# A change to a kernel

A Trainium2 kernel in Tile. Each change is traced through the code before it is run; then its result is given, and at the end why.

## The inputs

From the reference program:

~~~python
D_MODEL = 1024
BATCH = 1
SEQ = 1024
DEPTH = 1
HEAD_DIM = 64
MLA_HEADS = 8
MLA_Q_RANK = 256
MLA_KV_RANK = 128
MLA_NOPE_DIM = 64
MLA_ROPE_DIM = 32
MLA_V_DIM = HEAD_DIM
ROPE_THETA = 10000.0
DIL_HEADS = 8
DIL_PAIRS = ((128, 1), (512, 4), (2048, 16))
DIL_BLOCK = 128
DIL_WIDTH = DIL_HEADS * HEAD_DIM
MLA_WIDTH = MLA_HEADS * MLA_V_DIM
MIX_WIDTH = MLA_WIDTH + DIL_WIDTH
IN_SPLITS = (MLA_Q_RANK, MLA_KV_RANK, MLA_ROPE_DIM, DIL_WIDTH, DIL_WIDTH, DIL_WIDTH)
IN_WIDTH = sum(IN_SPLITS)
D_FF = 2816
CONV_WIDTH = 3
Q_BLOCK = 128
DN_ALPHA = (2.0 * DEPTH) ** 0.25
DN_BETA = (8.0 * DEPTH) ** -0.25
LN_EPS = 1e-5
RMS_EPS = 1e-6
kernel_name = "hybrid_mla_dilated_swa_convffn_deepnorm"
_drawn_inputs = setup_inputs
def setup_inputs(seed: int = 0) -> dict:
    key = jax.random.key(seed)
    ks = jax.random.split(key, 17)
    f32 = jnp.float32
    x = jax.random.normal(ks[0], (BATCH, SEQ, D_MODEL), f32)
    col_scale = jnp.concatenate([jnp.ones((IN_WIDTH - DIL_WIDTH,), f32),
                                 jnp.full((DIL_WIDTH,), DN_BETA, f32)])
    w_in = jax.random.normal(ks[1], (D_MODEL, IN_WIDTH), f32) * D_MODEL ** -0.5 * col_scale
    g_cq = 1.0 + 0.02 * jax.random.normal(ks[2], (MLA_Q_RANK,), f32)
    g_ckv = 1.0 + 0.02 * jax.random.normal(ks[3], (MLA_KV_RANK,), f32)
    w_uq = jax.random.normal(ks[4], (MLA_Q_RANK, MLA_HEADS, MLA_NOPE_DIM + MLA_ROPE_DIM), f32) * MLA_Q_RANK ** -0.5
    w_uk = jax.random.normal(ks[5], (MLA_KV_RANK, MLA_HEADS, MLA_NOPE_DIM), f32) * MLA_KV_RANK ** -0.5
    w_uv = jax.random.normal(ks[6], (MLA_KV_RANK, MLA_HEADS, MLA_V_DIM), f32) * MLA_KV_RANK ** -0.5 * DN_BETA
    w_o = jax.random.normal(ks[7], (MIX_WIDTH, D_MODEL), f32) * MIX_WIDTH ** -0.5 * DN_BETA
    ln1_g = 1.0 + 0.02 * jax.random.normal(ks[8], (D_MODEL,), f32)
    ln1_b = 0.02 * jax.random.normal(ks[9], (D_MODEL,), f32)
    w_up = jax.random.normal(ks[10], (D_MODEL, 2 * D_FF), f32) * D_MODEL ** -0.5 * DN_BETA
    conv_w = jax.random.normal(ks[11], (CONV_WIDTH, 2 * D_FF), f32) * CONV_WIDTH ** -0.5
    conv_b = 0.01 * jax.random.normal(ks[12], (2 * D_FF,), f32)
    w_down = jax.random.normal(ks[13], (D_FF, D_MODEL), f32) * D_FF ** -0.5 * DN_BETA
    ln2_g = 1.0 + 0.02 * jax.random.normal(ks[14], (D_MODEL,), f32)
    ln2_b = 0.02 * jax.random.normal(ks[15], (D_MODEL,), f32)
    return {"x": x, "w_in": w_in, "g_cq": g_cq, "g_ckv": g_ckv, "w_uq": w_uq,
            "w_uk": w_uk, "w_uv": w_uv, "w_o": w_o, "ln1_g": ln1_g, "ln1_b": ln1_b,
            "w_up": w_up, "conv_w": conv_w, "conv_b": conv_b, "w_down": w_down,
            "ln2_g": ln2_g, "ln2_b": ln2_b}
def setup_inputs(seed=0):
    import zlib
    import numpy as np
    out = dict(_drawn_inputs(seed))
    spreads = {}
    factors = {'g_cq': 8.0,
     'g_ckv': 8.0,
     'ln1_g': 8.418,
     'ln1_b': 8.096,
     'conv_b': 27.479,
     'ln2_g': 23.723,
     'ln2_b': 23.681}
    for name, (base, spread) in spreads.items():
        noise = np.random.default_rng([zlib.crc32(name.encode()), seed]).standard_normal(out[name].shape)
        drawn = base * np.exp(spread * noise) if base else spread * noise
        out[name] = __import__('jax').numpy.asarray(drawn.astype(out[name].dtype))
    for name, factor in factors.items():
        out[name] = (out[name] * factor).astype(out[name].dtype)
    return out
~~~

## The kernel

This version passes the check below.

~~~python
import math
from itertools import islice
from contextlib import ExitStack
import numpy as np
import concourse.bass as bass
from concourse import mybir
F32 = mybir.dt.float32
I32 = mybir.dt.int32
F32R = mybir.dt.float32r
AF = mybir.ActivationFunctionType
ALU = mybir.AluOpType
S = 1024
DM = 1024
NT = S // 128
KT = DM // 128
FF = 2816
NF = FF // 128
HEADS = 8
ALPHA = 2.0 ** 0.25
LN_EPS = 1e-5
RMS_EPS = 1e-6
NEG = -1.0e30
def layer_kernel(tc, xT, xn, wqk, wv, wc, gc, wuq, wuk, wuv, wo, lnv, wup, cw, wdn,
                 ident_d, dtab_d, mask_d, cse_d, cso_d, krt_d, out):
    nc = tc.nc
    ctx = ExitStack()
    with ctx:
        ec = ctx.enter_context
        const = ec(tc.tile_pool(name="const", bufs=1))
        k4 = ec(tc.tile_pool(name="k4", bufs=34))
        rot = ec(tc.tile_pool(name="rot", bufs=2))
        small = ec(tc.tile_pool(name="small", bufs=5))
        ps = ec(tc.tile_pool(name="ps", bufs=1, space=bass.MemoryType.PSUM))
        dram = ec(tc.tile_pool(name="dram", bufs=1, space=bass.MemoryType.DRAM))
        def big(name, shape=(128, 1024), dt=F32):
            return k4.tile(list(shape), dt, tag="k4", name=name)
        def raw(name, shape=(128, 1024)):
            return rot.tile(list(shape), F32, tag="raw", bufs=2, name=name)
        region = {}
        def stage(name):
            if region:
                region["cm"].__exit__(None, None, None)
            region["cm"] = tc.tile_pool(name=name, bufs=2)
            region["pool"] = region["cm"].__enter__()
        def rt(name, tag, bufs=2, shape=(128, 1024), dt=F32):
            return region["pool"].tile(list(shape), dt, tag=tag, bufs=bufs, name=name)
        def tt(name):
            return rt(name, "T")
        def wt_tile(name, shape, dt=F32R):
            return rot.tile(list(shape), dt, tag="w", bufs=4, name=name)
        def quart(name, tag, shape=(128, 256)):
            return small.tile(list(shape), F32, tag=tag, bufs=2, name=name)
        def half(name, tag):
            return rt(name, tag, 2, (128, 512), F32R)
        def pS(name):
            return ps.tile([128, 1024], F32, tag="S", bufs=2, name=name)
        def pT(name):
            return ps.tile([128, 512], F32, tag="T", bufs=2, name=name)
        def pO(name):
            return ps.tile([128, 512], F32, tag="O", bufs=1, name=name)
        def pM(name):
            return ps.tile([128, 512], F32, tag="M", bufs=1, name=name)
        def split(hi, lo, src, eng=nc.vector):
            nc.scalar.activation(hi, src, AF.Copy)
            eng.tensor_tensor(lo, src, hi.bitcast(F32), op=ALU.subtract)
        def load_split(name, src, shape, alloc=wt_tile, eng=nc.vector):
            r = raw(name + "_r", shape)
            nc.sync.dma_start(r, src)
            hi = alloc(name + "_h", shape, dt=F32R)
            lo = alloc(name + "_l", shape, dt=F32R)
            split(hi, lo, r, eng)
            return hi, lo
        def mm3(acc, a, b, first, last):
            nc.tensor.matmul(acc, a[0], b[0], start=first, stop=False)
            nc.tensor.matmul(acc, a[0], b[1], start=False, stop=False)
            nc.tensor.matmul(acc, a[1], b[0], start=False, stop=last)
        def rsqrt(out, v, n, eps):
            x = small.tile([128, n], F32, tag="rx", bufs=2, name="rx")
            y = small.tile([128, n], F32, tag="ry", bufs=2, name="ry")
            t = small.tile([128, n], F32, tag="rt", bufs=2, name="rt")
            nc.vector.tensor_scalar(x, v, eps, None, op0=ALU.add)
            yi = y.bitcast(I32)
            nc.vector.tensor_scalar(yi, x.bitcast(I32), 1, None, op0=ALU.logical_shift_right)
            nc.vector.tensor_scalar(yi, yi, -1.0, float(0x5F3759DF), op0=ALU.mult, op1=ALU.add)
            nc.vector.tensor_scalar(x, x, -0.5, None, op0=ALU.mult)
            for i in range(3):
                nc.vector.tensor_tensor(t, y, y, op=ALU.mult)
                nc.vector.tensor_tensor(t, t, x, op=ALU.mult)
                nc.vector.scalar_tensor_tensor(out if i == 2 else y, t, 1.5, y, op0=ALU.add, op1=ALU.mult)
        ident = const.tile([128, 128], F32, name="ident")
        ones = const.tile([128, 128], F32, name="ones")
        gcs = const.tile([128, 3], F32, name="gcs")
        cws = const.tile([128, 2 * NF, 4], F32, name="cws")
        def load_constants():
            nc.sync.dma_start(ident, ident_d)
            nc.gpsimd.memset(ones, 1.0)
            nc.sync.dma_start(gcs, gc)
            nc.sync.dma_start(cws, cw)
        oT = [dram.tile([2, 8, 128, 256], F32, name=f"oT{j}") for j in range(4)]
        x1d = [dram.tile([128, DM], F32, name=f"x1d{t}") for t in range(NT)]
        class Head:
            def __init__(self, pair, par, ops, table, scale, vt, ready):
                self.ready = ready
                self.pair, self.par, self.ops, self.table, self.scale, self.vt = pair, par, ops, table, scale, vt
                self.P, self.T, self.acc = {}, {}, {}
            def scores(self, qb):
                W = (qb + 1) * 128
                sc = pS("sc")
                n = 1 if W <= 512 else 2
                w = W // n
                ops = self.ops()
                for i, (Q, K) in enumerate(ops):
                    for c in range(n):
                        nc.tensor.matmul(sc[:, c * 512:c * 512 + w], Q[:, qb * 128:qb * 128 + 128],
                                         K[:, c * w:c * w + w], start=(i == 0), stop=(i == len(ops) - 1))
                scv = sc.rearrange("p (a b) -> p a b", a=2)[:, :n, :w]
                tv = self.table()[:, 1024 - W:1024].rearrange("p (a b) -> p a b", a=n)
                m = small.tile([128, 1], F32, tag="m", name="m")
                p = rt("p", f"P{qb}", 1, (128, W))
                pv = p.rearrange("p (a b) -> p a b", a=n)
                nc.vector.tensor_tensor_reduce(out=pv, in0=scv, in1=tv, scale=self.scale(qb), scalar=3.0e38,
                                               op0=ALU.add, op1=ALU.min, accum_out=m)
                den = small.tile([128, 1], F32, tag="den", name="den")
                nc.scalar.activation(p, p, AF.Exp, bias=m, scale=-1.0, accum_out=den)
                rden = small.tile([128, 1], F32, tag="rden", name="rden")
                nc.vector.reciprocal(rden, den)
                nc.gpsimd.tensor_scalar(p, p, rden, 1.0, op0=ALU.mult, op1=ALU.mult)
                self.P[qb] = p
                return len(ops) * n * max(0.107, w / 2370.0)
            def turn(self, j, b):
                T = pT("T")
                n, plan = 0, []
                for kb in (2 * b, 2 * b + 1):
                    qs = [q for q in (2 * j, 2 * j + 1) if q >= kb]
                    plan.append((kb, n, 128 * len(qs)))
                    for q in qs:
                        nc.tensor.transpose(T[:, n:n + 128], self.P[q][:, kb * 128:kb * 128 + 128], ident)
                        n += 128
                ph, pl = half("ph", "ph"), half("pl", "pl")
                split(ph[:, :n], pl[:, :n], T[:, :n])
                self.T[j, b] = ph, pl, plan
                return n / 1170.0
            def mix(self, j, b):
                if b == 0:
                    self.acc[j] = pO("acc")
                acc = self.acc[j]
                ph, pl, plan = self.T.pop((j, b))
                cost = 0.0
                for kb, o, w in plan:
                    dst = acc[:, 256 - w:256]
                    nc.tensor.matmul(dst, self.vt(kb), ph[:, o:o + w], start=(kb == 0), stop=False)
                    nc.tensor.matmul(dst, self.vt(kb), pl[:, o:o + w], start=False, stop=(kb == 2 * j + 1))
                    cost += 0.216
                if b == j:
                    o = quart("o", "o")
                    nc.scalar.activation(o, acc[:, :256], AF.Copy)
                    r = slice(64 * self.par, 64 * self.par + 64)
                    for i in range(2):
                        nc.sync.dma_start(oT[j][i, self.pair, r, :], o[64 * i:64 * i + 64, :])
                return cost
        ORDER = (3, 0, 2, 1)
        def pieces(j):
            t = [("turn", b) for b in range(j + 1)]
            x = [("mix", b) for b in range(j + 1)]
            q = [("scores", 0), ("scores", 1)]
            if j == 0:
                return [t[0], q[0], q[1], x[0]]
            r = [t[0], q[0], t[1], x[0], q[1]]
            for b in range(2, j + 1):
                r += [t[b], x[b - 1]]
            return r + [x[j]]
        def run(gen):
            for _ in gen:
                pass
        def chain(*gens):
            for g in gens:
                yield from g
        def attend(heads, fill_of):
            n = len(heads)
            stream = [(i, j) for i in range(n - 2) for j in ORDER]
            stream += [(n - 2, 3), (n - 2, 0), (n - 1, 3), (n - 2, 2), (n - 1, 2), (n - 2, 1), (n - 1, 0), (n - 1, 1)]
            for q in (0, 1):
                heads[0].scores(2 * stream[0][1] + q)
            credit = 0.0
            for k, (i, j) in enumerate(stream):
                h = heads[i]
                if (i < n - 1 and j == 3) or (i, j) == (n - 2, 2):
                    fill, share, whole = fill_of(i, j)
                nxt = stream[k + 1] if k + 1 < len(stream) else None
                ahead = stream[k + 2] if k + 2 < len(stream) else None
                if ahead and ahead[1] == 3 and whole:
                    run(fill)
                for what, b in pieces(j):
                    if what == "scores":
                        if nxt is None:
                            continue
                        while not heads[nxt[0]].ready():
                            credit -= next(fill)
                        credit += share * heads[nxt[0]].scores(2 * nxt[1] + b)
                    elif what == "turn":
                        credit += share * h.turn(j, b)
                    else:
                        credit += share * h.mix(j, b)
                    while credit > 0:
                        c = next(fill, None)
                        if c is None:
                            credit = 0.0
                        elif c == 0.0:
                            break
                        else:
                            credit -= c
            run(fill)
        dq = {}
        def evac_qk(h, g, acc):
            c = slice(g * 512, g * 512 + 512)
            f = rt("stage", "st", 2, (128, 512))
            nc.scalar.activation(f, acc, AF.Copy)
            for i in range(2):
                if g == 0:
                    dq[h, i] = big(f"d{i}", (128, 1024), F32R)
                t = dq[h, i]
                a, b = slice(64 * i, 64 * i + 64), slice(64 - 64 * i, 128 - 64 * i)
                nc.scalar.activation(t[a, c], f[a, :], AF.Copy)
                nc.vector.tensor_tensor(t[b, c], f[a, :], t[a, c].bitcast(F32), op=ALU.subtract)
        def swap_q(h):
            t = dq[h, 0]
            u = big("dqs", (128, 1024), F32R)
            nc.gpsimd.dma_start(u[0:64, :], t[64:128, :])
            nc.gpsimd.dma_start(u[64:128, :], t[0:64, :])
            dq[h, 2] = u
        xh, xl = [], []
        def load_x(kt, parts=1):
            r = raw("x_r")
            h, l = big("xh", dt=F32R), big("xl", dt=F32R)
            n = S // parts
            for i in range(parts):
                s = slice(i * n, i * n + n)
                nc.sync.dma_start(r[:, s], xT[kt * 128:kt * 128 + 128, s])
                split(h[:, s], l[:, s], r[:, s])
            xh.append(h)
            xl.append(l)
        def x3(kt, s):
            return xh[kt][:, s], xl[kt][:, s]
        def load_slab(i):
            return load_split("wqk", wqk[i], (128, KT, 128))
        def w3(wt, kt):
            return wt[0][:, kt, :], wt[1][:, kt, :]
        def in_qk(h, pacc):
            wt = load_slab(h)
            for g in range(2):
                acc = pacc("acc_qk")
                for kt in range(KT):
                    mm3(acc, w3(wt, kt), x3(kt, slice(g * 512, g * 512 + 512)), kt == 0, kt == KT - 1)
                    if kt % 2:
                        yield 1.3
                evac_qk(h, g, acc)
            swap_q(h)
        vf, vd = [], {}
        def split_v(pr):
            vd[pr] = [big("vd", (128, 4, 2, 128), F32R) for _ in range(2)]
            for i in range(2):
                f = vf[pr][:, 4 * i:4 * i + 4, :].rearrange("p t (h e) -> p t h e", h=2)
                split(vd[pr][i][:, :, :, 0:64], vd[pr][i][:, :, :, 64:128], f)
        def all_banks(name):
            s0, s1, t0, t1, o, m = pS(name), pS(name), pT(name), pT(name), pO(name), pM(name)
            return [t0, t1, m, o, s0[:, :512], s0[:, 512:], s1[:, :512], s1[:, 512:]]
        stage("att")
        vf += [big("vf", (128, NT, 128)) for _ in range(4)]
        accs = all_banks("acc_v")
        for kt in range(KT):
            if kt == 0:
                r, wt = raw("wv_r", (128, 2, 512)), (wt_tile("wv_h", (128, 2, 512)), wt_tile("wv_l", (128, 2, 512)))
                nc.sync.dma_start(r[:, 0], wv[0][:, 0])
                split(wt[0][:, 0], wt[1][:, 0], r[:, 0])
                load_x(0, 4)
                nc.sync.dma_start(r[:, 1], wv[0][:, 1])
                split(wt[0][:, 1], wt[1][:, 1], r[:, 1])
            else:
                if kt % 2 == 0:
                    wt = load_split("wv", wv[kt // 2], (128, 2, 512))
                load_x(kt)
            if kt == 2:
                load_constants()
            for t in range(NT):
                mm3(accs[t], x3(kt, slice(t * 128, t * 128 + 128)), w3(wt, kt % 2), kt == 0, kt == KT - 1)
        for t in range(NT):
            for pr in range(4):
                a, o = accs[t][:, pr * 128:pr * 128 + 128], vf[pr][:, t, :]
                if pr % 2:
                    nc.vector.tensor_copy(o, a)
                else:
                    nc.scalar.activation(o, a, AF.Copy)
        cT, cf = {}, {}
        KE, KO = {}, {}
        rs = const.tile([128, 8], F32, name="rs")
        rq = const.tile([128, 8], F32, name="rq")
        def in_c():
            ms = const.tile([128, 3, 8], F32, name="ms")
            for i in (2, 3, 0, 1):
                wt = load_split("wc", wc[i], (128, KT, 128))
                cf[i] = big("cf")
                if i == 3:
                    krt = tt("krt")
                    nc.sync.dma_start(krt, krt_d)
                for g in range(2):
                    s = slice(g * 512, g * 512 + 512)
                    acc = pT("acc_c")
                    for kt in range(KT):
                        mm3(acc, w3(wt, kt), x3(kt, s), kt == 0, kt == KT - 1)
                    f = rt("stage", "st", 2, (128, 512))
                    if i == 3:
                        nc.vector.tensor_tensor(f[0:64], acc[0:64], krt[0:64, s], op=ALU.mult)
                        nc.vector.tensor_tensor(acc[64:128], acc[64:128], krt[64:128, s], op=ALU.mult)
                        nc.vector.tensor_tensor(cf[i][0:64, s], acc[64:128], f[0:64], op=ALU.add)
                        nc.vector.tensor_tensor(cf[i][64:128, s], acc[64:128], f[0:64], op=ALU.add)
                        continue
                    nc.scalar.activation(cf[i][:, s], acc, AF.Copy, scale=gcs[:, i:i + 1])
                    nc.scalar.activation(f, acc, AF.Square)
                    T = pM("Tms")
                    for q in range(4):
                        nc.tensor.matmul(T[:, q:q + 1], f[:, q * 128:q * 128 + 128], ones[:, 0:1],
                                         start=True, stop=True)
                    nc.vector.tensor_copy(ms[:, i, 4 * g:4 * g + 4], T[:, 0:4])
                mv = small.tile([128, 8], F32, tag="mvc", bufs=1, name="mvc")
                if i == 1:
                    nc.vector.tensor_tensor(mv, ms[:, 0, :], ms[:, 1, :], op=ALU.add)
                    nc.vector.tensor_scalar(mv, mv, 1.0 / 256.0, None, op0=ALU.mult)
                    rsqrt(rq, mv, 8, RMS_EPS)
                    nc.vector.tensor_scalar(rq, rq, -1.0 / math.sqrt(96.0), None, op0=ALU.mult)
                if i == 2:
                    nc.vector.tensor_scalar(mv, ms[:, 2, :], 1.0 / 128.0, None, op0=ALU.mult)
                    rsqrt(rs, mv, 8, RMS_EPS)
            for g in range(2):
                s = slice(g * 512, g * 512 + 512)
                dg = rt("dg", "st", 2, (128, 4, 128))
                T = pO("Tbc")
                for q in range(4):
                    nc.gpsimd.tensor_scalar(dg[:, q], ident, rs[:, 4 * g + q:4 * g + q + 1], 1.0,
                                            op0=ALU.mult, op1=ALU.mult)
                    nc.tensor.matmul(T[:, q * 128:q * 128 + 128], ones, dg[:, q], start=True, stop=True)
                nc.vector.tensor_tensor(cf[2][:, s], cf[2][:, s], T, op=ALU.mult)
        in_c()
        split_v(0)
        run(in_qk(0, pT))
        L = {}
        def mla_prepare():
            L["mask"] = big("mask")
            nc.sync.dma_start(L["mask"], mask_d)
            for i, d in enumerate((cse_d, cso_d)):
                L["cs", i] = big("cs")
                nc.sync.dma_start(L["cs", i], d)
            L["uq"] = [load_split("uq", wuq[i], (128, 1024), big) for i in range(2)]
            uv = load_split("uv", wuv, (128, 512), big)
            L["uk"] = load_split("uk", wuk, (128, 512), big)
            for i in (2, 0, 1):
                cT[i] = (big("cTh", dt=F32R), big("cTl", dt=F32R))
                split(cT[i][0], cT[i][1], cf[i])
                yield 0.8
            for i in range(2):
                KE[i], KO[i] = big("KE", dt=F32R), big("KO", dt=F32R)
            for K, r in ((KE, slice(64, 128)), (KO, slice(0, 64))):
                split(K[0][r], K[1][r], cf[3][r])
                yield 0.8
            ckv = cT[2]
            vm = [[big("vm", (128, 2, 4, 128), F32R) for _ in range(4)] for _ in range(2)]
            L["v"] = vm
            for t in range(NT):
                acc = pM("acc_vm")
                s = slice(t * 128, t * 128 + 128)
                mm3(acc, (ckv[0][:, s], ckv[1][:, s]), (uv[0], uv[1]), True, True)
                f = rt("stage", "st", 2, (128, 512))
                nc.scalar.activation(f, acc, AF.Copy)
                acc = f
                for i in range(2):
                    a = acc[:, i * 256:i * 256 + 256].rearrange("p (h e) -> p h e", h=4)
                    o = vm[i][t // 2][:, t % 2]
                    split(o[:, :, 0:64], o[:, :, 64:128], a)
                yield 0.65
        def mla_qk(h):
            uk, uq, ckv = L["uk"], L["uq"], cT[2]
            c = slice((h // 2) * 128, (h // 2) * 128 + 128)
            for g in range(2):
                s = slice(g * 512, g * 512 + 512)
                acc = pM("acc_k")
                mm3(acc, (uk[0][:, c], uk[1][:, c]), (ckv[0][:, s], ckv[1][:, s]), True, True)
                K, r = (KO, slice(64, 128)) if h % 2 else (KE, slice(0, 64))
                split(K[0][r, s], K[1][r, s], acc[r, :])
                yield 0.65
            c = slice(h * 128, h * 128 + 128)
            qh, ql = big("qh", dt=F32R), big("ql", dt=F32R)
            L["q", h] = qh, ql
            qf = tt("qf")
            for g in range(2):
                s = slice(g * 512, g * 512 + 512)
                acc = pM("acc_q")
                for b in range(2):
                    mm3(acc, (uq[b][0][:, c], uq[b][1][:, c]), (cT[b][0][:, s], cT[b][1][:, s]), b == 0, b == 1)
                nc.vector.tensor_tensor(qf[:, s], acc, L["cs", h % 2][:, s], op=ALU.mult)
                nc.scalar.activation(qh[:, s], qf[:, s], AF.Copy)
                nc.gpsimd.tensor_tensor(ql[:, s], qf[:, s], qh[:, s].bitcast(F32), op=ALU.subtract)
                yield 1.3
            L["done", h] = True
        tabs = {}
        def load_tab(h):
            tabs[h] = tt("tab")
            nc.sync.dma_start(tabs[h], dtab_d[h])
        def dil_head(h):
            return Head(4 + h // 2, h % 2,
                        lambda: [(dq[h, 0], dq[h, 1]), (dq[h, 2], dq[h, 1])], lambda: tabs[h],
                        lambda qb: -0.125, lambda kb: vd[h // 2][kb // 4][:, kb % 4, h % 2, :],
                        lambda: (h, 2) in dq and h // 2 in vd)
        def mla_head(h):
            K = KO if h % 2 else KE
            return Head(h // 2, h % 2,
                        lambda: [(L["q", h][0], K[0]), (L["q", h][0], K[1]), (L["q", h][1], K[0])],
                        lambda: L["mask"], lambda qb: rq[:, qb:qb + 1],
                        lambda kb: L["v"][h // 4][kb // 2][:, kb % 2, h % 4, :],
                        lambda: ("done", h) in L)
        wos = []
        def load_wo(n):
            while n and len(wos) < 8:
                wos.append(load_split("wo", wo[len(wos)], (128, 1024), big, nc.gpsimd))
                n -= 1
        def lead_in():
            for h in range(1, 8):
                if h % 2 == 0:
                    split_v(h // 2)
                    yield 0.8
                yield from in_qk(h, pM)
            yield from mla_prepare()
            yield from mla_qk(0)
        lead = lead_in()
        def fill_of(i, j):
            if i < 8:
                if i + 1 < 8:
                    load_tab(i + 1)
                return lead, 1.1, i == 7
            h = i - 8
            if j == 2:
                return early(), 1.2, False
            if h >= 4:
                load_wo((2, 2, 4)[h - 4])
            return mla_qk(h + 1), 0.4, True
        def load_ln(i):
            r = []
            for k in range(2):
                t = big("lnv")
                nc.sync.dma_start(t, lnv[2 * i + k:2 * i + k + 1, :].to_broadcast([128, DM]))
                r.append(t)
            return r
        def layer_norm(hx, gb, parts=1, dst=None):
            st = small.tile([128, 2, 6], F32, tag="st", name="st")
            for c in range(2):
                nc.vector.bn_stats(st[:, c, :], hx[:, c * 512:c * 512 + 512])
            mv = small.tile([128, 2], F32, tag="mv", name="mv")
            nc.vector.bn_aggr(mv, st)
            rs = small.tile([128, 1], F32, tag="rs1", name="rs1")
            rsqrt(rs, mv[:, 1:2], 1, LN_EPS)
            for a in range(0, DM, DM // parts):
                c = slice(a, a + DM // parts)
                nc.vector.scalar_tensor_tensor(hx[:, c], hx[:, c], mv[:, 0:1], gb[0][:, c],
                                               op0=ALU.subtract, op1=ALU.mult)
            for a in range(0, DM, DM // parts):
                c = slice(a, a + DM // parts)
                nc.vector.scalar_tensor_tensor(hx[:, c], hx[:, c], rs, gb[1][:, c], op0=ALU.mult, op1=ALU.add)
                if dst is not None:
                    nc.sync.dma_start(dst[:, c], hx[:, c])
        def load_o(t):
            hs = []
            for i in range(2):
                hs.append(raw("ot", (128, 8, 128)))
                nc.sync.dma_start(hs[i], oT[t // 2][i, :, :, (t % 2) * 128:(t % 2) * 128 + 128]
                                  .rearrange("r p t -> p r t"))
            nc.gpsimd.tensor_tensor(hs[0], hs[0], hs[1], op=ALU.add)
            oh, ol = wt_tile("oh", (128, 8, 128)), wt_tile("ol", (128, 8, 128))
            split(oh, ol, hs[0])
            return oh, ol
        def project(acc, o, c):
            s = slice(c * 512, c * 512 + 512)
            for pr in range(8):
                mm3(acc, (o[0][:, pr, :], o[1][:, pr, :]), (wos[pr][0][:, s], wos[pr][1][:, s]), pr == 0, pr == 7)
                if pr % 2:
                    yield 1.3
        def residual1(hx, xr, acc, c):
            s = slice(c * 512, c * 512 + 512)
            nc.vector.scalar_tensor_tensor(hx[:, s], xr[:, s], ALPHA, acc, op0=ALU.mult, op1=ALU.add)
        first = []
        def early():
            load_wo(8)
            for t in (6, 7):
                o = load_o(t)
                hx = big("hx")
                nc.sync.dma_start(hx, xn[t * 128:t * 128 + 128, :])
                first.append((t, hx))
                yield 0.0
                for c in range(2):
                    acc = pM("acc_o")
                    yield from project(acc, o, c)
                    residual1(hx, hx, acc, c)
        load_tab(0)
        attend([dil_head(h) for h in range(8)] + [mla_head(h) for h in range(8)], fill_of)
        stage("ffn")
        ln1 = load_ln(0)
        x1T = [[(big("x1h", (128, 2, 512), F32R), big("x1l", (128, 2, 512), F32R)) for _ in range(4)]
               for _ in range(2)]
        def turn_x1(t, hx):
            layer_norm(hx, ln1, 1, x1d[t])
            g, tq = t // 4, t % 4
            for c in range(2):
                T = pT("Tx")
                for i in range(4):
                    nc.tensor.transpose(T[:, i * 128:i * 128 + 128],
                                        hx[:, (4 * c + i) * 128:(4 * c + i) * 128 + 128], ident)
                for kp in range(2):
                    h, l = x1T[g][2 * c + kp]
                    src = T[:, kp * 256:kp * 256 + 256].rearrange("p (a b) -> p a b", a=2)
                    split(h[:, :, tq * 128:tq * 128 + 128], l[:, :, tq * 128:tq * 128 + 128], src)
        for a in first:
            turn_x1(*a)
        for t in (4, 5, 0, 1, 2, 3):
            o = load_o(t)
            xr = rt("xr", "A", 4)
            nc.sync.dma_start(xr, xn[t * 128:t * 128 + 128, :])
            acc = pS("acc_o")
            hx = rt("hx", "y", 3)
            for c in range(2):
                run(project(acc[:, c * 512:c * 512 + 512], o, c))
            for c in range(2):
                residual1(hx, xr, acc[:, c * 512:c * 512 + 512], c)
            turn_x1(t, hx)
        act = []
        def up(i):
            wt = load_split("wup", wup[i], (128, KT, 128))
            acc = pS("acc_u")
            for g in (1, 0):
                for kt in range(KT):
                    h, l = x1T[g][kt // 2]
                    mm3(acc[:, g * 512:g * 512 + 512], w3(wt, kt), (h[:, kt % 2, :], l[:, kt % 2, :]),
                        kt == 0, kt == KT - 1)
            y = rt("y", "y", 3)
            nc.scalar.activation(y, acc, AF.Identity, scale=cws[:, i, 2:3], bias=cws[:, i, 3:4])
            nc.vector.scalar_tensor_tensor(y[:, 1:], acc[:, :S - 1], cws[:, i, 1:2], y[:, 1:],
                                           op0=ALU.mult, op1=ALU.add)
            nc.vector.scalar_tensor_tensor(y[:, 2:], acc[:, :S - 2], cws[:, i, 0:1], y[:, 2:],
                                           op0=ALU.mult, op1=ALU.add)
            return y
        for f in range(NF):
            ya = up(2 * f)
            yg = up(2 * f + 1)
            nc.scalar.activation(yg, yg, AF.Gelu_apprx_tanh)
            a = big("act") if f < 18 else rt("act", "A", 4)
            nc.vector.tensor_tensor(a, ya, yg, op=ALU.mult)
            act.append(a)
        ln2 = load_ln(1)
        TAIL = 4
        def residual(t, acc):
            xr = rt("x1r", "y", 3)
            nc.sync.dma_start(xr, x1d[t])
            hx = big("h2")
            for c in range(2):
                s = slice(c * 512, c * 512 + 512)
                nc.vector.scalar_tensor_tensor(hx[:, s], xr[:, s], ALPHA, acc[c], op0=ALU.mult, op1=ALU.add)
            return hx
        def finish(t, hx):
            layer_norm(hx, ln2, 2 if t == NT - 1 else 1, out[t * 128:t * 128 + 128, :])
        pending = []
        for g in range(2):
            banks = all_banks("acc_d")
            accs = [banks[2 * i:2 * i + 2] for i in range(4)]
            def down(f, tq, wt, ah, al, cs=(0, 1)):
                s = slice(tq * 128, tq * 128 + 128)
                for c in cs:
                    d = slice(c * 512, c * 512 + 512)
                    mm3(accs[tq][c], (ah[:, s], al[:, s]), (wt[0][:, d], wt[1][:, d]), f == 0, f == NF - 1)
            held = []
            for f in range(NF):
                tail = g == 1 and f >= NF - TAIL
                wt = load_split("wdn", wdn[f], (128, 1024), big if tail else wt_tile)
                if tail:
                    hl = big("ahl", (128, 2, 512), F32R)
                    ah, al = hl[:, 0, :], hl[:, 1, :]
                else:
                    ah, al = half("ah", "ph"), half("al", "pl")
                split(ah, al, act[f][:, g * 512:g * 512 + 512])
                if tail:
                    held.append((f, wt, ah, al))
                else:
                    for tq in range(4):
                        down(f, tq, wt, ah, al)
                if g == 1 and f % 4 == 2 and pending:
                    finish(*pending.pop(0))
            for tq in range(4):
                for cs in ((0,), (1,)) if tq == 3 else ((0, 1),):
                    for f, wt, ah, al in held:
                        down(f, tq, wt, ah, al, cs)
                hx = residual(4 * g + tq, accs[tq])
                if g == 0:
                    pending.append((tq, hx))
                else:
                    finish(4 + tq, hx)
        region["cm"].__exit__(None, None, None)
def _constants():
    f = np.float32
    ident = np.eye(128, dtype=f)
    d = (np.arange(128)[:, None] + 896 - np.arange(1024)[None, :]).astype(np.float64)
    c = (((d >= 0) & (d <= 128)).astype(np.float64) + ((d >= 0) & (d <= 512) & (d % 4 == 0))
         + ((d >= 0) & (d % 16 == 0)))
    lnc = np.log(np.where(c > 0, c, 1.0))
    dtab = np.stack([np.where(c > 0, 8.0 * (lnc - 2.0 ** -(h + 1) * d), NEG) for h in range(8)]).astype(f)
    mask = np.where(d >= 0, 0.0, NEG).astype(f)
    freqs = (10000.0 ** (-(np.arange(16) / 16.0))).astype(f)
    ang = (np.arange(S, dtype=f)[:, None] * freqs[None, :]).astype(np.float64)
    cos, sin = np.cos(ang).astype(f), np.sin(ang).astype(f)
    n = np.concatenate([cos, cos, -sin, sin], axis=1)
    krt = np.concatenate([cos.T] * 4 + [-sin.T, sin.T] * 2, axis=0)
    one = np.ones((64, S), f)
    cse = np.concatenate([one, n.T], axis=0)
    cso = np.concatenate([n.T, one], axis=0)
    return ident, dtab, mask, np.ascontiguousarray(cse), np.ascontiguousarray(cso), krt
def _lay_out(x, w_in, g_cq, g_ckv, w_uq, w_uk, w_uv, w_o, ln1_g, ln1_b, w_up, conv_w, conv_b, w_down,
             ln2_g, ln2_b):
    A = lambda a: np.ascontiguousarray(np.asarray(a))
    x, w_in, w_uq = A(x)[0], A(w_in), A(w_uq)
    def slab(w):
        return w.reshape(KT, 128, w.shape[1]).transpose(1, 0, 2)
    qk = []
    for h in range(8):
        c = 64 * h
        qk.append(slab(np.concatenate([w_in[:, 416 + c:480 + c], w_in[:, 928 + c:992 + c]], axis=1)))
    wv = w_in[:, 1440:1952].reshape(4, 2, 128, 512).transpose(0, 2, 1, 3)
    kr, ks = w_in[:, 384:416], np.concatenate([w_in[:, 400:416], w_in[:, 384:400]], axis=1)
    wc = np.stack([slab(w) for w in (w_in[:, :128], w_in[:, 128:256], w_in[:, 256:384],
                                     np.concatenate([kr, kr, ks, ks], axis=1))])
    gc = np.concatenate([A(g_cq), A(g_ckv)]).reshape(3, 128).T
    uq = []
    for h in range(8):
        w = w_uq[:, h]
        rope = np.concatenate([w[:, 64:96], w[:, 80:96], w[:, 64:80]], axis=1)
        uq.append(np.concatenate([w[:, :64], rope] if h % 2 == 0 else [rope, w[:, :64]], axis=1))
    wuq = np.concatenate(uq, axis=1).reshape(2, 128, 1024)
    lnv = np.stack([A(ln1_g), A(ln1_b), A(ln2_g), A(ln2_b)])
    w_up = A(w_up)
    wup, cwl = [], []
    cwb = np.concatenate([A(conv_w), A(conv_b)[None]], axis=0)
    for f in range(NF):
        for b in (0, FF):
            c = slice(b + 128 * f, b + 128 * f + 128)
            wup.append(slab(w_up[:, c]))
            cwl.append(cwb[:, c].T)
    cw = np.stack(cwl, axis=1)
    ident, dtab, mask, cse, cso, krt = _constants()
    return [x.T, x, np.stack(qk), wv, wc, gc, wuq, A(w_uk).reshape(128, 512), A(w_uv).reshape(128, 512),
            A(w_o).reshape(8, 128, 1024), lnv, np.stack(wup), cw, A(w_down).reshape(NF, 128, 1024),
            ident, dtab, mask, cse, cso, krt]
_NAMES = ["xT", "xn", "wqk", "wv", "wc", "gc", "wuq", "wuk", "wuv", "wo", "lnv", "wup", "cw", "wdn",
          "ident", "dtab", "mask", "cse", "cso", "krt"]
def kernel(**inputs):
    import concourse.bacc as _bacc
    import concourse.tile as _tile
    from concourse.bass_utils import run_bass_kernel_spmd as _run
    nc = _bacc.Bacc("TRN2", target_bir_lowering=False, num_devices=1)
    arrays, args = {}, []
    for name, a in zip(_NAMES, _lay_out(**inputs)):
        a = np.ascontiguousarray(a)
        arrays[f"in_{name}"] = a
        args.append(nc.dram_tensor(f"in_{name}", a.shape, mybir.dt.from_np(a.dtype), kind="ExternalInput").ap())
    args.append(nc.dram_tensor("out_0", (1, S, DM), F32, kind="ExternalOutput").ap())
    with _tile.TileContext(nc, schedule_with_timeline_sim=True) as tc:
        layer_kernel(tc, *args[:-1], args[-1].rearrange("b s d -> (b s) d"))
    r = _run(nc, [arrays], core_ids=[0])
    return r.results[0]["out_0"]
~~~

## The check

Each version is built for the chip and then run in the instruction-level simulator with its race detector on. The run must end, and the outputs must be finite and agree with the reference within bounds. A version can fail by a data race, a semaphore race, a deadlock, NaN or inf, wrong values, a read of memory that it has not written, or a refusal by the build. The simulator fills memory that was never written with NaN and refuses most reads of bytes that still belong to an earlier tile. Tile gives a tile its slot at its first write; tiles of one tag take their slots in the order in which the code first writes them, while other ready work may be reordered; a deadlock over slots is found when the kernel is built.

## Change 1, to the kernel above

~~~diff
--- before.py
+++ after.py
@@ -20,6 +20,7 @@
 LN_EPS = 1e-5
 RMS_EPS = 1e-6
 NEG = -1.0e30
+ND = 6
 def layer_kernel(tc, xT, xn, wqk, wv, wc, gc, wuq, wuk, wuv, wo, lnv, wup, cw, wdn,
                  ident_d, dtab_d, mask_d, cse_d, cso_d, krt_d, out):
     nc = tc.nc
@@ -27,13 +28,16 @@
     with ctx:
         ec = ctx.enter_context
         const = ec(tc.tile_pool(name="const", bufs=1))
-        k4 = ec(tc.tile_pool(name="k4", bufs=34))
+        k4 = ec(tc.tile_pool(name="k4", bufs=34 - ND))
+        kd = ec(tc.tile_pool(name="kd", bufs=ND))
         rot = ec(tc.tile_pool(name="rot", bufs=2))
         small = ec(tc.tile_pool(name="small", bufs=5))
         ps = ec(tc.tile_pool(name="ps", bufs=1, space=bass.MemoryType.PSUM))
         dram = ec(tc.tile_pool(name="dram", bufs=1, space=bass.MemoryType.DRAM))
         def big(name, shape=(128, 1024), dt=F32):
             return k4.tile(list(shape), dt, tag="k4", name=name)
+        def bigd(name, shape=(128, 1024), dt=F32):
+            return kd.tile(list(shape), dt, tag="kd", name=name)
         def raw(name, shape=(128, 1024)):
             return rot.tile(list(shape), F32, tag="raw", bufs=2, name=name)
         region = {}
@@ -70,6 +74,12 @@
             lo = alloc(name + "_l", shape, dt=F32R)
             split(hi, lo, r, eng)
             return hi, lo
+        def load_pair(name, src):
+            r = raw(name + "_r", (128, 512))
+            nc.sync.dma_start(r, src)
+            t = big(name, (128, 2, 512), F32R)
+            split(t[:, 0], t[:, 1], r, nc.gpsimd)
+            return t[:, 0], t[:, 1]
         def mm3(acc, a, b, first, last):
             nc.tensor.matmul(acc, a[0], b[0], start=first, stop=False)
             nc.tensor.matmul(acc, a[0], b[1], start=False, stop=False)
@@ -217,14 +227,14 @@
             nc.scalar.activation(f, acc, AF.Copy)
             for i in range(2):
                 if g == 0:
-                    dq[h, i] = big(f"d{i}", (128, 1024), F32R)
+                    dq[h, i] = bigd(f"d{i}", (128, 1024), F32R)
                 t = dq[h, i]
                 a, b = slice(64 * i, 64 * i + 64), slice(64 - 64 * i, 128 - 64 * i)
                 nc.scalar.activation(t[a, c], f[a, :], AF.Copy)
                 nc.vector.tensor_tensor(t[b, c], f[a, :], t[a, c].bitcast(F32), op=ALU.subtract)
         def swap_q(h):
             t = dq[h, 0]
-            u = big("dqs", (128, 1024), F32R)
+            u = bigd("dqs", (128, 1024), F32R)
             nc.gpsimd.dma_start(u[0:64, :], t[64:128, :])
             nc.gpsimd.dma_start(u[64:128, :], t[0:64, :])
             dq[h, 2] = u
@@ -349,17 +359,17 @@
             for i, d in enumerate((cse_d, cso_d)):
                 L["cs", i] = big("cs")
                 nc.sync.dma_start(L["cs", i], d)
-            L["uq"] = [load_split("uq", wuq[i], (128, 1024), big) for i in range(2)]
-            uv = load_split("uv", wuv, (128, 512), big)
-            L["uk"] = load_split("uk", wuk, (128, 512), big)
+            L["uq"] = [load_split("uq", wuq[i], (128, 1024), big, nc.gpsimd) for i in range(2)]
+            uv = load_pair("uv", wuv)
+            L["uk"] = load_pair("uk", wuk)
             for i in (2, 0, 1):
                 cT[i] = (big("cTh", dt=F32R), big("cTl", dt=F32R))
-                split(cT[i][0], cT[i][1], cf[i])
+                split(cT[i][0], cT[i][1], cf[i], nc.gpsimd)
                 yield 0.8
             for i in range(2):
                 KE[i], KO[i] = big("KE", dt=F32R), big("KO", dt=F32R)
             for K, r in ((KE, slice(64, 128)), (KO, slice(0, 64))):
-                split(K[0][r], K[1][r], cf[3][r])
+                split(K[0][r], K[1][r], cf[3][r], nc.gpsimd)
                 yield 0.8
             ckv = cT[2]
             vm = [[big("vm", (128, 2, 4, 128), F32R) for _ in range(4)] for _ in range(2)]
@@ -387,7 +397,7 @@
                 split(K[0][r, s], K[1][r, s], acc[r, :])
                 yield 0.65
             c = slice(h * 128, h * 128 + 128)
-            qh, ql = big("qh", dt=F32R), big("ql", dt=F32R)
+            qh, ql = bigd("qh", dt=F32R), bigd("ql", dt=F32R)
             L["q", h] = qh, ql
             qf = tt("qf")
             for g in range(2):
@@ -419,7 +429,7 @@
         wos = []
         def load_wo(n):
             while n and len(wos) < 8:
-                wos.append(load_split("wo", wo[len(wos)], (128, 1024), big, nc.gpsimd))
+                wos.append(load_split("wo", wo[len(wos)], (128, 1024), bigd if len(wos) >= 7 else big, nc.gpsimd))
                 n -= 1
         def lead_in():
             for h in range(1, 8):
@@ -548,7 +558,7 @@
             ya = up(2 * f)
             yg = up(2 * f + 1)
             nc.scalar.activation(yg, yg, AF.Gelu_apprx_tanh)
-            a = big("act") if f < 18 else rt("act", "A", 4)
+            a = bigd("act") if f < ND else big("act") if f < 18 else rt("act", "A", 4)
             nc.vector.tensor_tensor(a, ya, yg, op=ALU.mult)
             act.append(a)
         ln2 = load_ln(1)
~~~

### Trace

1. The hunks in order.
- `ND = 6`: the 34 slots of `k4` become 28 in `k4` and 6 in a new pool `kd` (tag "kd", 4 KiB slots).
- `bigd`: allocates from `kd`. `load_pair`: one `k4` tile (128, 2, 512), hi and lo in its halves.
- `evac_qk`, `swap_q`: d0, d1, dqs move to `kd`.
- `mla_prepare`: uq splits on gpsimd; uv and uk through `load_pair`; the cT and K splits on gpsimd.
- `mla_qk`: qh, ql move to `kd`.
- `load_wo`: index 7 goes to `kd`.
- `act`: f 0..5 in `kd`, 6..17 in `k4`, 18..21 in "A".

2. Space and operands. 28 + 6 = 34 slots of 4 KiB, as before; no growth. `load_pair` fills 2*512*4 = 4096 bytes, one slot. `t[:, 0]` is a [128, 512] view, so `uk[0][:, c]` with c up to 512 and moving operand `uv[0]` have the same shapes as before. Both halves are written by `split(t[:, 0], t[:, 1], r, nc.gpsimd)` before the matmuls read them.

The gpsimd subtracts read raw tiles, `cf` and F32R tiles through `bitcast(F32)`, all SBUF. The Trainium skill's PSUM page bars GpSimd from PSUM; splits sourced from `acc` or `T` keep the default nc.vector, so the bar is not met. In the K split, hi, lo and source all use the same partition range `r`, so within one such subtract each Q7 core reads and writes the same partitions.

3. `kd` in the dilated heads. Per head: d0, d1, dqs. Heads 0 and 1 fill 6. d0 of head 2 waits for head 0's last scores. Could those scores need in_qk(2)? They need dq of head 0, pS, the P tiles and a table; none comes from in_qk(2). In_qk(2) may hold the single "M" bank and "st" slots meanwhile, which no dilated head uses. Middle trip: d0(5) waits for head 3. Last trip: d0(7) waits for head 5. Same answer each time, no cycle.

4. `k4` up to the end of the dilated work. x gives 16, vf 4, cf 4: 24. vd[0]: 26, then vf[0] frees: 25. vd[1]: 27, then 26. vd[2]: 28, then 27. vd[3] would reach 29, so its second tile waits for a vd[0] tile, freed by the mixes of heads 0 and 1. Those depend on dq(0), dq(1) and the vd[0] already written, none on vd[3]. It is a wait, not a cycle.

5. `mla_prepare` in `k4`. mask 1, cs 2, uq 4, uv 1, uk 1, cT 6, K 4 come to 19; vm adds 8: 27. Before that, x frees on in_qk(7)'s matmuls, and cf frees on the cT and K splits. Peak before K: 15 + 4 cf + at most 6 vd = 25. At the vm tiles 28 - 19 = 9 are available; with both vd[3] tiles alive only 7 vm fit, and the eighth waits for a vd[3] tile. `run(fill)` writes vm before the last pieces of dilated head 7 are written in the code. Do those pieces need vm? Their turns read P, and their mixes read `vd[3]`, ph/pl and "O"; no `k4` allocation. Head 8's scores follow head 7's in the pS and P tags. The wait resolves by reordering of ready work.

6. MLA heads in `kd`. qh/ql pairs of three heads fit in 6; qh0 waits for dilated head 6's scores, ql1 for head 7's. The riskier order: at (14, 3) `load_wo(4)` runs before `mla_qk(7)`, so the tag order is qh6, ql6, wo7h, wo7l, qh7, ql7. wo7h waits for MLA head 4's q; qh7 for head 5's. Both are earlier heads.

7. Can wo7 stall qh7 in a circle? wo7 needs a raw slot; raw has 2, so wo5 must be split first, hence wo3, wo4, wo5 need `k4` slots. With vm[0] (4 tiles) freed after head 3: mask 1, cs 2, uq 4, uk 1, cT 6, K 4, vm[1] 4 = 22, leaving 6 for wo0, wo1, wo2. wo3 needs frees from cs, uq, cT, uk, which end in `mla_qk(7)`. Does their release need qh7? The q matmuls go to `pM`, and the accumulator is read only by `nc.vector.tensor_tensor(qf[:, s], acc, L["cs", h % 2][:, s], op=ALU.mult)`. That writes qf, tag "T", whose slot depends on ql5. So both g trips finish without qh7. KO's rewrite needs only head 5's scores. After that 13 tiles free (cs 2, uq 4, uk 1, cT 6): mask 1 + K 4 + vm 4 + wo 14 = 23. Then wo3..wo6, wo7, qh7 follow in order. Closed. hx of `early()` makes 25.

8. The start of the FFN stage. `k4`: wo 14, hx 2, ln1 2, x1T[1] 8 = 26, after mask, K and vm are freed. The two hx free: 24. x1T[0] needs 8, only 4 are free: the second half of `turn_x1(0, hx)` (c = 1) waits for wo tiles, hence for `project` at t = 3, the last trip. Does that project depend on turn 0?
- Tx(0, c=1) holds one "T" bank; Tx(1, c=0) passes through the other, and Tx(1, c=1) holds it.
- hx on "y" has 3 slots: hx0, hx1, hx2 all get one; hx3 cannot.
- pS has 2: acc for t=3 needs `residual1` of t=1, which writes hx1. It has its slot.
- oh/ol on "w" (4): t=3 needs t=1's projection done. raw frees with each `load_o`. xr on "A" (4) frees at each residual.

So the matmuls of t=3 complete without hx3, since hx3 is first written only in `residual1`. The 14 wo tiles then free, x1T[0] gets its last 4, and everything drains. With two "y" slots it would have closed into a circle; there are three.

9. act. `kd`: 6 acts need wo7 freed, which t=3's projection does, and the q tiles gone. `k4`: x1T 16 + 12 acts = 28, exactly full once ln1 is freed by turn t=3. f 18..21 use "A", 4 slots, after xr. ln2 then waits for x1T, freed by the last `up`, which needs no `k4`. No cycle.

10. Down projection. ln2 2, acts 12, h2 4 in g = 0: 18. In g = 1, the tail takes 3 per f, 12 in all; the acts f 6..17 are split and freed, and the four pending h2 finish at f = 2, 6, 10, 14. 2 + 12 + 4 new h2 = 18. Fits. Acts in `kd` are read by `act[f]` in both g and keep their tiles.

11. Values. The hi/lo split is the same arithmetic on another engine; `wos[7]` is appended in the same list position, so `project` reads the right pair. Each moved name keeps its dictionary key: `dq[h, i]`, `L["q", h]`, `act`. Tile tracks the new pool's accesses as it does the others.

12. Weighing. The riskiest places are x1T[0] with only 4 free slots (step 8) and wo7 ahead of qh7 (step 7). The first closes because the t=3 matmuls need no hx3, the second because the accumulator goes to qf, not qh. All other counts fit or wait on earlier independent work. The forecast is a pass, with some remaining risk in slot ordering.

Verdict before the run: it passes the check (chance of passing: 86 in 100).

### Result

The version passed the check.

## Why change 1 passed

A near version deadlocked:

~~~text
DeadlockException: Deadlock detected!
Tile qh_5089 (needed by I-5100, InstActivation from kernel.py::409) is waiting for a slot of tag 'kd' of pool 'kd' (bufs=6); all of that tag's slots are held by wo_h_4694, wo_h_4700, wo_h_4995, wo_l_4695, wo_l_4701, wo_l_4996.
If the tiles on a line above must be live at the same time, raise bufs= for their tag or give some of them another tag.
  line 678, in kernel: with _tile.TileContext(nc, schedule_with_timeline_sim=True) as tc:
~~~

From that version to this one:

~~~diff
--- before.py
+++ after.py
@@ -430,5 +430,5 @@
         def load_wo(n):
             while n and len(wos) < 8:
-                wos.append(load_split("wo", wo[len(wos)], (128, 1024), bigd if len(wos) < ND // 2 else big, nc.gpsimd))
+                wos.append(load_split("wo", wo[len(wos)], (128, 1024), bigd if len(wos) >= 7 else big, nc.gpsimd))
                 n -= 1
         def lead_in():
~~~

The tight place is tag "kd", which has 6 slots shared by the query tiles of the MLA heads and some output weights. A `wo` tile is held until the last `project`. Its inputs come through `load_o` from `oT`, which every head must fill first.

In the near version `bigd if len(wos) < ND // 2 else big` put wo0, wo1 and wo2 in `kd`: 3 pairs, 6 slots. `load_wo((2, 2, 4)[h - 4])` writes wo0 and wo1 before `mla_qk(5)`, and wo2 before `mla_qk(6)`. The message names three `wo_h` and three `wo_l` tiles as holders and a `qh` tile as the waiter, likely head 6's. That head cannot score, `oT` stays incomplete, and no projection releases a weight.

With `len(wos) >= 7` only wo7's pair enters `kd`, at the `load_wo(4)` before `mla_qk(7)`. The live tiles are then q4, q5 and q6; wo7 takes head 4's two slots and qh7, ql7 take head 5's. Four slots always remain for queries. The other seven pairs take 14 `k4` slots, where the 13 tiles released through `mla_qk(7)` make room. The rule comes from the code and the message: long-lived tiles must not fill a tag that their own release depends on.

On a chip. No chip run of this version is shown, and a pass in the simulator leaves that open.

The trace in hindsight. The forecast was right. Steps 6 and 7 decided it: wo7 precedes qh7, their `kd` slots come from earlier heads, and the `k4` releases from `mla_qk(7)` that wo7 waits for through the raw slots do not need qh7; the counts 22, 13 and 23 recount correctly.

Step 8 is false in two places. "hx3 cannot": the transposes into both Tx banks finish, and with the `x1d` store they are the last reads of hx0, so hx0 is released and hx3 can take its slot. "With two "y" slots it would have closed into a circle": hx2 could reuse hx0's slot and hx3 could reuse hx1's, so no circle follows (not run). The step's conclusion stands, since the t=3 matmuls need no hx3.

The pass settles the slot-order doubts of steps 5 to 9 for the build.

To carry over. When a pool is split and long-lived weights share a tag with per-head tiles, list the first writes in code order and check that the weights, which are released only after all heads finish, leave slots for every later head.
